# A change to a kernel

A Trainium2 kernel in raw Bass. Each change is traced through the code before it is run; then its result is given, and at the end why.

## The inputs

From the reference program:

~~~python
D_MODEL = 2048
BATCH = 1
SEQ = 256
DEPTH = 2
EPS = 1e-6
M_WIDTH = D_MODEL // 4
M_HEAD_DIM = 128
M_HEADS = M_WIDTH // M_HEAD_DIM
M_CHUNK = 128
M_CONV = 4
S_WIDTH = D_MODEL // 4
S_GROUP = 16
S_GROUPS = S_WIDTH // S_GROUP
S_STATE = 64
S_DT_MIN = 0.001
S_DT_MAX = 0.1
N_WIDTH = D_MODEL - M_WIDTH - S_WIDTH
N_HEAD_DIM = 128
N_HEADS = N_WIDTH // N_HEAD_DIM
N_KV_HEADS = N_HEADS // 4
CMP_BLOCK = 32
CMP_STRIDE = 16
CMP_HIDDEN = N_HEAD_DIM
SLC_BLOCK = 64
SLC_TOPK = 16
WINDOW = 512
Q_BLOCK = 128
ROPE_THETA = 10000.0
NEG_INF = -1e30
FORCED_SCORE = 1e9
D_FF = ((8 * D_MODEL // 3 + 127) // 128) * 128
FFN_CONV = 3
PROJ_SIZES = (2 * M_WIDTH, M_WIDTH, M_WIDTH, M_HEADS, M_HEADS, S_WIDTH, N_WIDTH, 6 * N_KV_HEADS * N_HEAD_DIM, 3 * N_HEADS)
D_PROJ = 4 * M_WIDTH + 2 * M_HEADS + S_WIDTH + N_WIDTH + 6 * N_KV_HEADS * N_HEAD_DIM + 3 * N_HEADS
kernel_name = "hybrid_mlstm_s5_nsa_trunk"
~~~

The reference program's inputs, by name, type and shape:

~~~text
x: float32 [1, 256, 2048]
c: float32 [1, 2048]
positions: int32 [1, 256]
w_ada: float32 [2, 2048, 12288]
b_ada: float32 [2, 12288]
g_pre_mix: float32 [2, 2048]
g_post_mix: float32 [2, 2048]
g_pre_ffn: float32 [2, 2048]
g_post_ffn: float32 [2, 2048]
w_in: float32 [2, 2048, 5152]
w_out: float32 [2, 2048, 2048]
m_conv_w: float32 [2, 4, 1024]
m_conv_b: float32 [2, 1024]
m_i_bias: float32 [2, 4]
m_f_bias: float32 [2, 4]
m_norm_g: float32 [2, 4, 128]
s_lam_re: float32 [2, 32, 64]
s_lam_im: float32 [2, 32, 64]
s_log_dt: float32 [2, 32]
s_b_re: float32 [2, 32, 64, 16]
s_b_im: float32 [2, 32, 64, 16]
s_c_re: float32 [2, 32, 16, 64]
s_c_im: float32 [2, 32, 16, 64]
s_d: float32 [2, 512]
s_w_glu: float32 [2, 512, 512]
s_b_glu: float32 [2, 512]
n_cmp_pos: float32 [2, 2, 32, 128]
n_cmp_w1: float32 [2, 2, 4096, 128]
n_cmp_w2: float32 [2, 2, 128, 128]
f_w_up: float32 [2, 2048, 11008]
f_conv_w: float32 [2, 3, 5504]
f_conv_b: float32 [2, 5504]
f_w_down: float32 [2, 5504, 2048]
~~~

## The kernel

This version passes the check below. Parts that the changes do not touch are left out, as marked.

~~~python
import numpy as np
import concourse.bass as bass
from concourse import mybir
from concourse.alu_op_type import AluOpType as ALU
from contextlib import ExitStack
F32 = mybir.dt.float32
F32R = mybir.dt.float32r
I32 = mybir.dt.int32
ACT = mybir.ActivationFunctionType
AX = mybir.AxisListType
P = 128
D, SEQ, DEPTH = 2048, 256, 2
EPS = 1e-6
KT = D // P
TT = SEQ // P
# ... lines 16 to 20 left out
SQ = ST // UT
SC = 2 * S_GROUP
SL = 4
# ... lines 24 to 29 left out
DFF = ((8 * D // 3 + 127) // 128) * 128
FT = DFF // P
# ... lines 32 to 40 left out
CH = KT * P // 2
KH = KT // 2
RING = 5
SPLIT = 4
# ... lines 45 to 49 left out
C_CMP = 82
N_CMP = 8
C_OUT = C_CMP + N_CMP
C_UP = C_OUT + 2 * KT
C_DOWN = C_UP + 4 * FT
CHUNKS = C_DOWN + 2 * FT
BODY = 20
S_OUT = C_CMP
S_UP = S_OUT + 2 * KT
S_DOWN = S_UP + 4 * FT
NS = S_DOWN + 2 * FT
# ... lines 61 to 63 left out
NXS = 2 * KT + FT
FREE = 5
T_O, T_U, T_Q, T_KV, T_QK, T_V = 0, 4, 8, 16, 28, 36
# ... lines 67 to 74 left out
K_OUT = (*range(8, KT), *range(4, 8), *range(4))
# ... lines 76 to 80 left out
def _ring_places():
    split, raw, at = [], [], 0
# ... lines 83 to 100 left out
UC = 1024
UNITS = 6 * D // UC
UG = UC // P
UCH = KT
# ... lines 105 to 128 left out
def trunk(nc, x, c_cols, pos, consts, aux_d, ada_d, ada_b, glu_d, stream, out):
    with ExitStack() as ctx:
        def sb(name, shape, dt=F32):
            return ctx.enter_context(nc.sbuf_tensor(name, shape, dt))
        xs = sb("xs", [P, TT, D])
        at_xs = nc.sbuf_base - TT * D * 4
        side = nc.alloc_sbuf_tensor_at("side", [P, TT * D], F32, offset=at_xs, align_bytes=32)
        scratch = sb("scratch", [P, 2 * KT * SEQ])
        at = nc.sbuf_base - 2 * KT * SEQ * 4
        hT = nc.alloc_sbuf_tensor_at("hT", [P, KT, 2, SEQ], F32R, offset=at, align_bytes=32)
        hT_hi, hT_lo = hT[:, :, 0, :], hT[:, :, 1, :]
        mix = sb("mix", [P, NMIX, SEQ])
        ring = sb("ring", [P, RING, CH])
        w_hi = sb("w_hi", [P, SPLIT, CH], F32R)
        at_hi = nc.sbuf_base - SPLIT * CH * 4
        w_lo = sb("w_lo", [P, SPLIT, CH], F32R)
        at_lo = nc.sbuf_base - SPLIT * CH * 4
        x_hi = sb("x_hi", [P, 2, SEQ], F32R)
# ... lines 147 to 149 left out
        x_lo = sb("x_lo", [P, 2, SEQ], F32R)
        ff_u = nc.alloc_sbuf_tensor_at("ff_u", [P, 2, SEQ], F32, offset=nc.sbuf_base - 2 * SEQ * 4, align_bytes=32)
        sg24 = nc.alloc_sbuf_tensor_at("sg24", [3 * NH, SEQ], F32, offset=nc.sbuf_base - 2 * SEQ * 4, align_bytes=32)
        ada_w = sb("ada_w", [P, ASLOT, UC])
        ada_acc = sb("ada_acc", [P, 2, UC])
        aux = sb("aux", [P, A_W])
        cst = sb("cst", [P, K_W])
        rope_c = sb("rope_c", [P, SEQ])
        rope_s = sb("rope_s", [P, SEQ])
        mod = sb("mod", [P, 3, KT])
        mod2 = sb("mod2", [P, 3, KT])
        modA = sb("modA", [P, KT])
        gg = sb("gg", [P, KT])
        cs = sb("cs", [P, KT])
        craw = sb("craw", [P, KT])
        stat = sb("stat", [P, 8])
        half_sum = sb("half_sum", [P, 4])
        s5p = sb("s5p", [P, 22, ST])
        apow = sb("apow", [P, 2, ST, SL + 1])
        d_in = nc.dram_tensor("s5_in_w", (DEPTH, 2, 2, P, SH * P), F32).ap()
        d_out = nc.dram_tensor("s5_out_w", (DEPTH, 2, 2, P, SH * P), F32).ap()
        d_own = nc.dram_tensor("s5_own_w", (DEPTH, 2, P, SH * P), F32).ap()
        gates_t = sb("gates_t", [P, TT, 3 * NH])
        gt_d = nc.dram_tensor("gate_rows", (DEPTH, 2, D), F32).ap()
        x_d = nc.dram_tensor("x_kept", (P, TT, D), F32).ap()
        rcol = sb("rcol", [4, 4])
        bcol = sb("bcol", [P, 4, MH])
        att_s = sb("att_s", [P, 2, 16])
        ps = ctx.enter_context(nc.psum_tensor("ps", [P, 8, 512], F32))
        def A(name, a=None, b=None, p=P):
            o, w = A_OFF[name]
            return aux[0:p, o + (a or 0):o + (w if b is None else b)]
        def K(name, a=None, b=None, p=P):
            o, w = K_OFF[name]
            return cst[0:p, o + (a or 0):o + (w if b is None else b)]
        ident, ones = K("ident"), K("ones")
        class Signal:
            def __init__(self, name, per_layer=None):
                self.sem = ctx.enter_context(nc.semaphore(name))
                self.per_layer = per_layer
                self.given = 0
            def by(self, ins, n=1):
                self.given += n
                ins.then_inc(self.sem, n)
                return ins
            def wait(self, eng, l, k):
                eng.wait_ge(self.sem, l * self.per_layer + k)
            def chain(self, eng, l, ins):
                self.by(ins)
                eng.wait_ge(self.sem, self.given)
# ... lines 200 to 206 left out
        w_used = sem("w_used")
# ... lines 208 to 210 left out
        xhi_ready, xlo_ready = sem("xhi_ready"), sem("xlo_ready")
# ... lines 212 to 218 left out
        rms_act = Signal("rms_act", 8)
        rstd = Signal("rstd", 8)
        dve = Signal("dve", DVE_STEPS)
        act = Signal("act", ACT_STEPS)
        x_ready = Signal("x_ready", 4)
        xn_ready = Signal("xn_ready", 4 * XN_PARTS)
        h_tr = Signal("h_tr", 16)
        modA_ready = Signal("modA_ready", 2)
        h_hi = Signal("h_hi", 2 * KT)
        h_tmp = Signal("h_tmp", 2 * (8 - len(H_BY_ACT)))
        h_lo = Signal("h_lo", 16)
        first_done, half_sq = Signal("first_done", 2), Signal("half_sq", 2)
        gg_ready = Signal("gg_ready", 2)
        gt_out, gt_in = sem("gt_out"), sem("gt_in")
        in_ev = Signal("in_ev", NT)
        qk_cv = Signal("qk_cv", 8)
        gate_ev = Signal("gate_ev", 2)
        s5_pd, s5_pa = Signal("s5_pd", 3), Signal("s5_pa", 4)
# ... lines 237 to 264 left out
        m_num, m_inv, m_h, m_ss, m_rs, m_out = (Signal(n, 2) for n in ("m_num", "m_inv", "m_h", "m_ss", "m_rs", "m_out"))
        m_sig, m_qib_ready = Signal("m_sig", 1), Signal("m_qib_ready", 1)
        m_tr = Signal("m_tr", 2)
        ff_tap, ff_conv, ff_gelu, ff_mul = sem("ff_tap"), sem("ff_conv"), sem("ff_gelu"), sem("ff_mul")
        ff_side, ff_sum = sem("ff_side"), sem("ff_sum")
# ... lines 270 to 273 left out
        gt_row = mix[:, W_S5 + 4:W_S5 + 12, :].rearrange("p a b -> p (a b)")
# ... lines 275 to 284 left out
        SP5 = lambda i: s5p[:, i, :]
        xn = mix[:, 0:KT, :].rearrange("p a b -> p (a b)").rearrange("p (t d) -> p t d", t=TT)
        o_gated = mix[:, KT:2 * KT, :].rearrange("p a b -> p (a b)").rearrange("p (t d) -> p t d", t=TT)
# ... lines 288 to 293 stand in the diff
            return (mod2, mod)[n % 2]
        def mod_col(u):
            u = u % UNITS
            m, at = (mod2, (u - 4) * UG) if 4 <= u < 10 else (mod, (u + 2) % UNITS * UG)
            return m[:, :, :].rearrange("p a b -> p (a b)")[:, at:at + UG]
        def mtile(t):
            return mix[:, t, :] if isinstance(t, int) else mix[:, bass.ds(t, 1), :].rearrange("p a b -> p (a b)")
        psf = ps[:, :, :].rearrange("p a b -> p (a b)")
# ... lines 302 to 322 left out
        M_DEN = 16
# ... lines 324 to 328 left out
        def _(sp):
# ... lines 330 to 336 left out
            def load(l, at, src):
                s = at % RING
                before = [q for q in RING_USED if q < at and q % RING == s]
                if at >= RING_OUT + RING:
                    sp.wait_ge(raw_free, l * NS + S_OUT + at - RING_OUT - RING + 1)
                elif before:
# ... lines 343 to 345 left out
                    else:
                        sp.wait_ge(raw_free, l * NS + RING_SPLIT.index(q) + 1)
                elif l:
                    sp.wait_ge(raw_free, l * NS - RING + s + 1)
                else:
                    sp.wait_ge(ada_step, max(n for n in range(HEAD_UNITS * UCH) if n % HEAD_SLOTS == s) + 1)
                to = ring[:, s, :]
                if at in RING_RAW[R_GLU:]:
                    to = to.rearrange("p (k n) -> p k n", k=4)
                sp.dma_start(to, src).then_inc(ring_full[s], 16)
# ... lines 356 to 369 left out
            for l in range(DEPTH):
# ... lines 371 to 388 left out
                with sp.Fori(7, CYCLES) as cyc:
                    for s in range(RING):
                        at = sp.snap(cyc * RING + (l * CHUNKS + C_OUT + s))
                        sp.wait_ge(raw_free, cyc * RING + (l * NS + S_OUT + s - RING + 1))
# ... lines 393 to 400 left out
        def _(pool):
            def wait(sem_, value):
                value = value if isinstance(value, int) else pool.to_reg(value)
                pool.wait_ge(c_in, 16)
                pool.wait_ge(sem_, value)
            def bias(u, a, red):
# ... lines 407 to 430 left out
            for l in range(DEPTH):
# ... lines 432 to 480 left out
                if l < DEPTH - 1:
                    wait(w_used, l * NS + S_DOWN + 1)
                    pool.dma_start(aux[:, :], aux_d[l + 1, :, :]).then_inc(aux_in, 16)
        @block.tensor
        def _(pe):
# ... lines 486 to 489 left out
            def reduce_unit(u, a, free, bank=7, col=0):
# ... lines 491 to 493 left out
                for k in range(UG):
                    m = pe.matmul(ps[:, bank, col + k:col + k + 1], ada_acc[:, a, k * P:(k + 1) * P], ones[:, 0:1], start=True, stop=True)
# ... lines 496 to 506 left out
            def first_proj(l):
                for half in range(2):
                    for b in range(4 * half, 4 * half + 4):
                        for n in range(2):
                            if b == 4 * half:
                                split_ready(l * NS + (2 + half if n else half))
                            if n or b == 0:
                                h_lo.wait(pe, l, min(b + n + 1, 8))
                            for k in (2 * b, 2 * b + 1):
                                ks = slice(k % KH * P, (k % KH + 1) * P)
                                for p, (w, h) in enumerate(((w_hi, hT_hi), (w_hi, hT_lo), (w_lo, hT_hi))):
                                    m = pe.matmul(ps[:, n, 0:SEQ], w[:, 2 * n + half, ks], h[:, k, :],
                                                  start=k == 0 and p == 0, stop=k == KT - 1 and p == 2)
                            if b % 4 == 3 and n == 0:
                                m.then_inc(w_used, 1)
                m.then_inc(w_used, 2)
            def proj(l, c, bank):
                for half in range(2):
                    split_ready(l * NS + c + half)
                    s = (c + half) % SPLIT
                    for kk in range(KH):
                        k = half * KH + kk
                        ks = slice(kk * P, (kk + 1) * P)
                        for p, (w, h) in enumerate(((w_hi, hT_hi), (w_hi, hT_lo), (w_lo, hT_hi))):
# ... lines 531 to 541 stand in the diff
                        for p, (xx, w) in enumerate(((x_hi, w_hi), (x_hi, w_lo), (x_lo, w_hi))):
# ... lines 543 to 549 stand in the diff
                    for j in range(2):
                        if t == 0:
                            pe.wait_ge(xlo_ready, x0 + j + 1)
                        for half in range(2):
                            if t == 0:
                                split_ready(n + 2 * j + half)
# ... lines 556 to 562 stand in the diff
                    if t == 0:
                        first_done.by(m)
            pe.wait_ge(cst_in, 16)
            for u in range(4):
                reduce_unit(u, u % 2, u)
            for l in range(DEPTH):
# ... lines 569 to 755 left out
                for n, t in enumerate(ORDER):
# ... lines 757 to 793 left out
                    if n == MB_TILE:
                        glu_z.wait(pe, l, 4)
                        mg_d.wait(pe, l, 2)
                        for ck in range(2):
                            pe.transpose(ps[:, 7, 4 * ck:4 * ck + 4], rows(3, ck * P, (ck + 1) * P), K("ident", 0, 4, 4))
                        m_row.wait(pe, l, 1)
                        for ck in range(2):
                            m = pe.transpose(ps[:, 7, 8 + 4 * ck:12 + 4 * ck], rows(0, ck * P, (ck + 1) * P), K("ident", 0, 4, 4))
# ... lines 802 to 819 left out
                def piece(j):
                    half = j // KT
                    c = S_OUT + j
                    pe.wait_ge(xlo_ready, l * NXS + j + 1)
                    split_ready(l * NS + c)
                    for t in range(TT):
                        ts_ = slice(t * P, (t + 1) * P)
                        for p, (xx, w) in enumerate(((x_hi, w_hi), (x_hi, w_lo), (x_lo, w_hi))):
                            for b in range(2):
                                m = pe.matmul(ps[:, 4 * t + 2 * half + b, :], xx[:, j % 2, ts_],
                                              w[:, c % SPLIT, b * 512:(b + 1) * 512],
                                              start=j % KT == 0 and p == 0, stop=j == KT - 1 and p == 2)
                    m.then_inc(w_used, 1)
# ... lines 833 to 846 stand in the diff
                                m.then_inc(w_used, 1)
                        if t == 0:
                            first_done.by(m)
                def m_sums(ck, num, den):
                    for h in range(MH):
                        hs, col = slice(h * P, (h + 1) * P), slice(M_DEN + h, M_DEN + h + 1)
                        pe.matmul(ps[:, num, hs], m_swb[ck][:, hs], vm[:, ck, h, :], start=True, stop=ck == 0)
                        m = pe.matmul(ps[:, den, col], m_swb[ck][:, hs], ones[:, 0:1], start=True, stop=ck == 0)
                        if ck:
                            pe.matmul(ps[:, num, hs], m_qib[:, hs], m_C[:, hs], start=False, stop=True)
                            m = pe.matmul(ps[:, den, col], m_qib[:, hs], m_n[:, h:h + 1], start=False, stop=True)
# ... lines 858 to 880 left out
                for h in range(MH):
                    hs = slice(h * P, (h + 1) * P)
# ... lines 883 to 895 left out
                piece(3)
                piece(4)
                m_back(1, 2)
# ... lines 899 to 905 stand in the diff
                for a in range(N_OUT[l]):
                    reduce_unit(U_OUT[l] + a, a, U_OUT[l], 0, a * UG)
                pe.wait_ge(mod_ready, l * UNITS + 10)
                norm_transposes(l, 1)
                def first_up():
                    for half in range(2):
                        for b in range(4 * half, 4 * half + 4):
                            for n in range(2):
                                if b == 4 * half:
                                    split_ready(l * NS + S_UP + (2 + half if n else half))
                                if b == 0:
                                    pe.wait_ge(ff_sum, l * (FREE + 2 * FT) + n + 1)
                                if n or b == 0:
                                    h_lo.wait(pe, l, 8 + min(b + n + 1, 8))
                                s = (S_UP + 2 * n + half) % SPLIT
                                for k in (2 * b, 2 * b + 1):
                                    ks = slice(k % KH * P, (k % KH + 1) * P)
                                    pe.matmul(ps[:, n, :], w_hi[:, s, ks], hT[:, k, :, :], start=k == 0, stop=False)
                                    m = pe.matmul(ps[:, n, SEQ:2 * SEQ], w_lo[:, s, ks], hT_hi[:, k, :],
                                                  start=False, stop=k == KT - 1)
                                if b % 4 == 3 and n == 0:
                                    m.then_inc(w_used, 1)
                    m.then_inc(w_used, 2)
                def wide_proj(n, c, bank, free):
                    for half in range(2):
                        split_ready(n + half)
                        if half == 0:
                            pe.wait_ge(ff_sum, free)
                        s = (c + half) % SPLIT
                        for kk in range(KH):
                            k = half * KH + kk
                            ks = slice(kk * P, (kk + 1) * P)
                            pe.matmul(ps[:, bank, :], w_hi[:, s, ks], hT[:, k, :, :], start=k == 0, stop=False)
                            m = pe.matmul(ps[:, bank, SEQ:2 * SEQ], w_lo[:, s, ks], hT_hi[:, k, :],
                                          start=False, stop=k == KT - 1)
                        m.then_inc(w_used, 1)
                def up(i, k):
                    for col in range(2):
                        c = S_UP + 4 * k + 2 * col
                        wide_proj(l * NS + i * BODY + c, c, (2 * k + col) % FREE,
                                  l * (FREE + 2 * FT) + i * 10 + (2 * k + col + 1))
                first_up()
                for k in range(1, 5):
                    up(0, k)
                reduce_unit(U_UP[l], 0, U_UP[l])
                with pe.Fori(1, N_UP[l]) as i:
                    for k in range(5):
                        up(i, k)
                    reduce_unit(i + U_UP[l], 0, i + U_UP[l])
                if N_UP[l] < 8:
                    with pe.Fori(N_UP[l], 8) as i:
                        for k in range(5):
# ... lines 958 to 967 stand in the diff
                    for k in range(10):
                        down(i, k)
                down(4, 0)
                last_to_tokens(l, (l + 1) * NS - 4, (l + 1) * NXS - 2, NS - 4, FT - 2)
        @block.scalar
        def _(s):
            s.wait_ge(c_in, 16)
            s.activation(cs[:, :], craw[:, :], ACT.Silu).then_inc(cs_ready, 1)
            for n, dst in enumerate((rope_s, rope_c)):
# ... lines 977 to 979 left out
            def apart(sem_, value):
                value = value if isinstance(value, int) else s.to_reg(value)
                s.wait_ge(c_in, 16)
                s.wait_ge(sem_, value)
            for l in range(DEPTH):
                def w_head(c, i=0, used=True, l=l):
                    at = ring_place(c)
                    s.wait_ge(ring_full[at % RING], i * (BODY // RING * 16) + ring_count(l, at))
# ... lines 988 to 998 stand in the diff
                            x_ready.wait(s, l, n - 2 + t + 1)
                        src = xs[:, t, :]
                    else:
                        if t == 0:
                            first_done.wait(s, l, n // 2 + 1)
                        else:
                            s.wait_ge(w_used, l * NS + (S_UP if n == 1 else NS))
                        src = psf[:, t * D:(t + 1) * D]
                    if n == 1:
                        rms_act.by(s.activation(junk[:, D // 2:D], src[:, D // 2:D], ACT.Square, accum_out=stat[:, t:t + 1]))
                        bias = half_sum[:, 2 + t:3 + t]
                    else:
                        rms_act.by(s.activation(junk, src, ACT.Square, accum_out=stat[:, t:t + 1]))
                        bias = K("eps")
                    rms_act.wait(s, l, 2 * n + t + 1)
                    rstd.by(s.activation(stat[:, 2 + t:3 + t], stat[:, t:t + 1], ACT.Sqrt, bias=bias, scale=1.0 / D))
                def first_half(t):
                    if t == 0:
                        s.wait_ge(w_used, l * NS + S_OUT + KT)
                    half_sq.by(s.activation(junk[:, 0:D // 2], psf[:, t * D:t * D + D // 2], ACT.Square,
                                            accum_out=half_sum[:, t:t + 1]))
                    half_sq.wait(s, l, t + 1)
                    act.chain(s, l, s.activation(half_sum[:, 2 + t:3 + t], half_sum[:, t:t + 1], ACT.Identity,
                                                 bias=K("eps"), scale=1.0 / D))
                def joint(n, l, c):
                    rms(2 * n + 1, 0)
                    if c is not None:
# ... lines 1026 to 1028 left out
                    if c is not None:
# ... lines 1030 to 1033 left out
                def h_evac(n):
                    modA_ready.wait(s, l, n + 1)
                    for b in range(8):
                        h_tr.wait(s, l, 8 * n + b + 1)
                        for k in (2 * b, 2 * b + 1):
                            src = ps[:, b, k % 2 * SEQ:(k % 2 + 1) * SEQ]
                            if b in H_BY_ACT:
                                s.activation(h_t[:, k, :], src, ACT.Identity, bias=modw(n + 1)[:, 1, k:k + 1],
                                             scale=modA[:, k:k + 1])
                            h_hi.by(s.activation(hT_hi[:, k, :], src, ACT.Identity, bias=modw(n + 1)[:, 1, k:k + 1],
                                                 scale=modA[:, k:k + 1]))
# ... lines 1045 to 1047 left out
                def gate_spread(n):
                    s.wait_ge(gt_out, (2 * l + n + 1) * 16)
                    s.dma_start(gt_row, gt_d[l, n, :].partition_broadcast(P)).then_inc(gt_in, 16)
# ... lines 1051 to 1056 left out
                def in_tile(n):
                    s.wait_ge(w_used, l * NS + 2 * n + 2)
                    t, bank = ORDER[n], n % 2
                    src = ps[:, bank, 0:SEQ]
# ... lines 1061 to 1065 left out
                    elif T_QK <= t < T_V:
                        at = A_OFF["m_conv_w"][0] + 4 * (t - T_QK) + 3
# ... lines 1068 to 1071 left out
                    else:
# ... lines 1073 to 1075 left out
                        if n2 is not None:
                            to = rp_buf(n2)[:, t - ROPE_TILES[n2], :]
# ... lines 1078 to 1096 left out
                def in_weights(ut):
# ... lines 1098 to 1103 left out
                    to = slice(ut % 2 * 512, ut % 2 * 512 + 512)
                    s.dma_start(d_in[l, :, ut // 2, :, to].rearrange("r p x -> p r x"), pw_in).then_inc(st_in, 16)
                def out_weights(ut):
# ... lines 1107 to 1109 left out
                    to = slice(ut % 2 * 512, ut % 2 * 512 + 512)
# ... lines 1111 to 1113 left out
                def own_weights(ut):
# ... lines 1115 to 1118 left out
                    src = ps[0:SC, 4, :].rearrange("p (j x) -> p j x", j=SQ)
# ... lines 1120 to 1126 left out
                def s5_gelu(h):
                    raw_used.wait(s, l, R_OUT + 3 * h + 3)
                    y = ps[:, 6 - h, :].rearrange("p (u q n) -> p u q n", u=2, q=SQ)
                    for q in range(SQ):
                        to = mix[SC * q:SC * (q + 1), T_U + 2 * h:T_U + 2 * h + 2, :].rearrange("p a (n s) -> p a n s", s=SL)
# ... lines 1132 to 1134 left out
                def exps(n):
# ... lines 1136 to 1138 left out
                    for h in range(GQ):
                        e = s.activation(pr[:, n % 2, h, 0:nk], pr[:, n % 2, h, 0:nk], ACT.Exp,
                                         bias=att_s[:, n % 2, h:h + 1], accum_out=att_s[:, n % 2, 4 + h:5 + h])
# ... lines 1142 to 1162 left out
                for n in range(NT):
# ... lines 1164 to 1209 left out
                    if n in (ITEM_TILE - 2, ITEM_TILE):
# ... lines 1211 to 1213 left out
                        vt_ev.by(s.activation(vtok[:, a, :, :, :].rearrange("p h s e -> p (h s e)"), ps[:, 4, :], ACT.Copy))
# ... lines 1215 to 1220 left out
                    if n == ITEM_TILE + 1:
                        gate_ev.wait(s, l, 2)
                        act.chain(s, l, s.activation(rows(2), rows(1), ACT.Abs))
                        act.chain(s, l, s.activation(rows(2), rows(2), ACT.Exp, scale=-1.0))
                        mg_a.by(s.activation(rows(2), rows(2), ACT.Ln, bias=1.0))
                    if n == ITEM_TILE + 4:
                        mg_d.wait(s, l, 2)
                        m_row.by(s.activation(rows(0), rows(5), ACT.Exp, scale=-1.0))
                        m_row.by(s.activation(rows(2, P), rows(4, P), ACT.Exp, scale=-1.0, bias=rcol[:, 0:1]))
# ... lines 1230 to 1240 left out
                    if n == MB_TILE:
                        mb_mm.wait(s, l, 1)
                        mb_ev.by(s.activation(bcol[:, :, :].rearrange("p c h -> p (c h)"), ps[:, 7, 0:16], ACT.Copy))
                    if n in (NT - 3, NT - 2):
                        ck = n - NT + 3
                        vt_mm.wait(s, l, 3 + ck)
                        vt_ev.by(s.activation(vm[:, ck, :, :].rearrange("p h e -> p (h e)"), ps[:, 7, :], ACT.Copy))
                def piece(j):
# ... lines 1249 to 1255 stand in the diff
                        hs = slice(h * P, (h + 1) * P)
                        m = s.activation(m_tb[:, hs], ps[:, bank, hs], ACT.Square, scale=m_r[ck][:, h:h + 1],
                                         accum_out=m_ssq[ck][:, h:h + 1])
                    m_ss.by(m)
                    m_ss.wait(s, l, ck + 1)
                    m_rs.by(s.activation(m_q[ck], m_ssq[ck], ACT.Sqrt, bias=K("eps"), scale=1.0 / HD))
                m_dlog.wait(s, l, 1)
                m_exp.by(s.activation(m_dt[0], m_dt[0], ACT.Exp))
                for j in range(2):
                    x_head(j, K_OUT[j])
# ... lines 1266 to 1269 left out
                m_cev.by(s.activation(m_C, ps[:, 7, :], ACT.Copy))
                m_cev.by(s.activation(m_n[:, 0:MH], ps[:, 2, 0:MH], ACT.Copy))
# ... lines 1272 to 1280 left out
                for j in range(5, 2 * KT - 2):
                    if j == KT - 4:
                        m_out.wait(s, l, 2)
# ... lines 1284 to 1287 left out
                joint(0, l, S_UP)
                h_evac(1)
                wo, bo = A_OFF["f_conv_w"][0], A_OFF["f_conv_b"][0]
                def gelu(i, k):
                    t = mtile(i * 5 + k)
                    apart(ff_conv, (l * FT + i * 5 + k) * 2 + 2)
                    s.activation(t, t, ACT.Gelu_apprx_tanh).then_inc(ff_gelu, 1)
                def tap(i, k):
# ... lines 1296 to 1298 left out
                    apart(ff_sum, l * (FREE + 2 * FT) + i * 10 + (FREE + 2 * k + 1))
                    s.activation(mtile(t), ff_a[:, k % 2, :], ACT.Identity, scale=w, bias=b).then_inc(ff_tap, 1)
                def side(i, k, col):
                    if col:
                        apart(ff_mul, l * (FREE + FT) + i * 5 + (FREE + k))
# ... lines 1304 to 1310 stand in the diff
                        gelu(i, k - 1)
                    w_head(c + 1, i)
# ... lines 1313 to 1318 stand in the diff
                    up(0, k, k == 0)
                with s.Fori(1, 8) as i:
# ... lines 1321 to 1340 stand in the diff
                down(4, 0, True)
                gate_spread(1)
                joint(1, l + 1, 0 if l < DEPTH - 1 else None)
        @block.vector
        def _(v):
            def tt(o, a, b, op):
                return v.tensor_tensor(o, a, b, op)
# ... lines 1348 to 1351 left out
            def reduced_angle(step, src, k, r, shifted, scratch):
                step(ts(k, src, TURN, MAGIC, ALU.mult, ALU.add))
                step(ts(k, k, -MAGIC, None, ALU.add, ALU.bypass))
                step(stt(r, k, -PI_1, src, ALU.mult, ALU.add))
# ... lines 1356 to 1370 left out
            pro(ts(mix[:, 0, :], mix[:, 0, :], K("inv_freq"), None, ALU.mult, ALU.bypass))
# ... lines 1372 to 1382 left out
            def ada_finish(u, col, bank=7):
                v.wait_ge(ada_red, u + 1)
                v.tensor_copy(col, ps[:, bank, 0:UG]).then_inc(mod_ready, 1)
            modf = mod[:, :, :].rearrange("p a b -> p (a b)")
# ... lines 1387 to 1406 left out
            for l in range(DEPTH):
                step = lambda ins: dve.chain(v, l, ins)
                def scaled(n, t, l=l):
                    rstd.wait(v, l, 4 * n + t + 1)
                    dve.by(v.reciprocal(stat[:, 4 + t:5 + t], stat[:, 2 + t:3 + t]))
                    v.wait_ge(dve.sem, dve.given)
                    for i in range(XN_PARTS):
                        part = slice(i * D // XN_PARTS, (i + 1) * D // XN_PARTS)
                        xn_ready.by(ts(xn[:, t, part], xs[:, t, part], stat[:, 4 + t:5 + t], None, ALU.mult, ALU.bypass))
# ... lines 1416 to 1418 left out
                def norm_in(n, c):
                    modA_ready.wait(v, l, n + 1)
                    for b in range(8):
# ... lines 1422 to 1424 left out
                        if b not in H_BY_ACT:
# ... lines 1426 to 1428 left out
                            h_tmp.chain(v, l, w)
                        h_lo.by(tt(hT_lo[:, 2 * b:2 * b + 2, :], h_t[:, 2 * b:2 * b + 2, :],
                                   hT_hi[:, 2 * b:2 * b + 2, :].bitcast(F32), ALU.subtract))
                def w_rest(c, i=0, l=l):
# ... lines 1433 to 1441 stand in the diff
                    if t == 0:
                        v.wait_ge(gt_in, (2 * l + 1) * 16)
                    half_sq.wait(v, l, t + 1)
                    gated_out(t, 0, D // 2)
                def residual(n, t):
                    if t == 0:
                        if n == 0:
# ... lines 1449 to 1455 stand in the diff
                    x_ready.by(stt(xs[:, t, :], o_gated[:, t, :], stat[:, 6 + t:7 + t], xs[:, t, :], ALU.mult, ALU.add))
                    x_ready.wait(v, l, 2 * n + t + 1)
                def joint(n, l, c, units, at, gain):
                    residual(n, 0)
# ... lines 1460 to 1462 left out
                    if units is not None:
                        v.wait_ge(ada_red, units + 2)
                        v.tensor_copy(mod2f[:, at * UG:(at + 2) * UG], ps[:, 0, 0:2 * UG]).then_inc(mod_ready, 2)
# ... lines 1466 to 1625 left out
                def qk_conv(n):
                    t = ORDER[n]
                    src, dst = ps[:, n % 2, 0:SEQ], mix[:, t, :]
                    at = A_OFF["m_conv_w"][0] + 4 * (t - T_QK)
# ... lines 1630 to 1736 left out
                def m_gated(ck, bank):
# ... lines 1738 to 1743 left out
                    m_out.by(d)
# ... lines 1745 to 1747 left out
                        ada_chunk(U_OUT[l] + j // UCH, j % UCH, j // UCH)
                    ada_done[0] = min(ada_done[0] + n, N_OUT[l] * UCH)
                def piece(j):
# ... lines 1751 to 1757 stand in the diff
                m_weights(0, 3)
                m_decay(1)
                m_kt.wait(v, l, 1)
                for h in range(MH):
                    hs = slice(h * P, (h + 1) * P)
# ... lines 1763 to 1788 left out
                for j in range(6, 2 * KT - 2):
                    if j == KT - 4:
                        m_out.wait(v, l, 2)
# ... lines 1792 to 1797 left out
                joint(0, l, S_UP, U_OUT[l], 4, "g_pre_ffn")
                v.sem_inc(ff_mul, FREE)
                v.sem_inc(ff_sum, FREE)
                norm_in(1, S_UP)
                wo = A_OFF["f_conv_w"][0]
                def conv(i, k):
                    t = i * 5 + k
                    g = mtile(t)
                    w = aux[:, wo + 3 * t:wo + 3 * t + 3] if isinstance(t, int) else aux[:, bass.ds(t * 3 + wo, 3)]
                    a = ff_a[:, k % 2, :]
                    v.wait_ge(ff_tap, l * FT + i * 5 + (k + 1))
                    for j in (1, 2):
                        if j == 2:
                            v.wait_ge(ff_conv, (l * FT + i * 5 + k) * 2 + 1)
                        stt(g[:, j:SEQ], a[:, 0:SEQ - j], w[:, 2 - j:3 - j], g[:, j:SEQ], ALU.mult,
                            ALU.add).then_inc(ff_conv, 1)
                def gated(i, k):
                    g = mtile(i * 5 + k)
                    v.wait_ge(ff_gelu, l * FT + i * 5 + (k + 1))
                    v.wait_ge(ff_sum, l * (FREE + 2 * FT) + i * 10 + (FREE + 2 * k + 2))
                    tt(g, g, ff_u[:, k % 5 % 2, :], ALU.mult).then_inc(ff_mul, 1)
                def summed(i, k, col):
# ... lines 1820 to 1826 stand in the diff
                        gated(i, k - 1)
                    w_rest(c + 1, i)
# ... lines 1829 to 1834 stand in the diff
                        u = ada + U_UP[l]
                        if k < 4:
                            for j in range(4 * k, 4 * k + 4):
                                ada_chunk(u, j)
                        else:
                            ada_finish(u, to[:, bass.ds((ada - at) * UG, UG)])
                for k in range(5):
                    up(0, k, k == 0, 0)
                with v.Fori(1, min(N_UP[l], 6)) as i:
                    for k in range(5):
                        up(i, k, False, i)
                if N_UP[l] == 8:
                    with v.Fori(6, 8) as i:
                        for k in range(5):
                            up(i, k, False, i, mod2f, 6)
                else:
                    with v.Fori(N_UP[l], 8) as i:
# ... lines 1852 to 1871 stand in the diff
                        for j in range(UCH * N_DOWN[l] * (10 * i + k) // 40, UCH * N_DOWN[l] * (10 * i + k + 1) // 40):
                            ada_chunk(U_DOWN[l] + j // UCH, j % UCH, j // UCH)
                down(4, 0, True)
# ... lines 1875 to 1877 left out
                    for t in range(TT):
                        residual(1, t)
        wrong = [(str(sg.sem), sg.given, sg.per_layer) for sg in every if sg.given != DEPTH * sg.per_layer]
        assert not wrong, wrong
ROPE_TILES = [T_KC, T_KS, T_KW, T_Q, T_Q + 2, T_Q + 4, T_Q + 6]
ROPE_STEPS = (8, 12)
DVE_STEPS, ACT_STEPS = 211, 4
H_BY_ACT = (2, 5, 7)
ROPE_OF = {t + h: n for n, t in enumerate(ROPE_TILES) for h in range(2)}
ROPE_AT = [ORDER.index(t + 1) + 1 for t in ROPE_TILES[1:]]
S5_B = (6, 9, 12, 15)
ITEM_TILE = 27
GT_SLOT = 33
# ... lines 1891 to 1893 left out
def _weights(i):
# ... lines 1895 to 1901 left out
    at = 0
    for c0, n in ((2056, 4), (2568, 8), (3592, 12), (0, 8), (1024, 4), (1536, 4)):
        out[:, at:at + 2 * n] = columns(w_in, c0, n)
        at += 2 * n
    gates = np.zeros((DEPTH, D, P), np.float32)
# ... lines 1907 to 1911 left out
    up = out[:, C_UP:C_DOWN].reshape(DEPTH, FT, 2, 2, P, CH)
    for branch in range(2):
        up[:, :, branch] = columns(i["f_w_up"], branch * DFF, FT).reshape(DEPTH, FT, 2, P, CH)
    out[:, C_DOWN:] = rows(i["f_w_down"], FT)
# ... lines 1916 to 1972 left out
def kernel(**inputs):
# ... lines 1974 to 1976 left out
    ada = i["w_ada"].reshape(DEPTH, UCH, P, UNITS, UC).transpose(0, 3, 1, 2, 4)
# ... lines 1978 to 1995 left out
~~~

## The check

Each version is built for the chip and then run in the instruction-level simulator with its race detector on. The run must end, and the outputs must be finite and agree with the reference within bounds. A version can fail by a data race, a semaphore race, a deadlock, NaN or inf, wrong values, a read of memory that it has not written, or a refusal by the build. The simulator fills memory that was never written with NaN and refuses most reads of bytes that still belong to an earlier tile.

## Change 1, to the kernel above

~~~diff
--- before.py
+++ after.py
@@ -288,6 +288,12 @@
         hflat = scratch[:, 0:2 * D]
         h_t = mix[:, KT:2 * KT, :]
         junk = mix[:, 2 * KT:2 * KT + 8, :].rearrange("p a b -> p (a b)")
+        LAST = 4
+        def x_out(j):
+            k = j - (2 * KT - LAST)
+            if 0 <= k < LAST - 2:
+                return hT_hi[:, k, :], hT_lo[:, k, :]
+            return x_hi[:, j % 2, :], x_lo[:, j % 2, :]
         def raw(n):
             return ring[:, RING_RAW[n] % RING, :]
         def modw(n):
@@ -531,11 +537,13 @@
                             m = pe.matmul(ps[:, bank, 0:SEQ], w[:, s, ks], h[:, k, :],
                                           start=k == 0 and p == 0, stop=k == KT - 1 and p == 2)
                     m.then_inc(w_used, 1)
-            def to_tokens(n, x0, c, k):
-                xs_ = k % 2
+            def to_tokens(n, x0, c, k, summed=None):
+                xs_ = (k + 1) % 2
                 pe.wait_ge(xlo_ready, x0 + 1)
-                for half in range(2):
+                for half in (range(2) if summed is None else (1, 0)):
                     split_ready(n + half)
+                    if summed is not None:
+                        pe.wait_ge(ff_sum, summed if half == 0 else summed - 2)
                     s = (c + half) % SPLIT
                     for t in range(TT):
                         ts_ = slice(t * P, (t + 1) * P)
@@ -543,7 +551,10 @@
                             for b in range(2):
                                 m = pe.matmul(ps[:, 4 * t + 2 * half + b, :], xx[:, xs_, ts_], w[:, s, b * 512:(b + 1) * 512],
                                               start=k == 0 and p == 0, stop=False)
-                    m.then_inc(w_used, 1)
+                    if summed is None:
+                        m.then_inc(w_used, 1)
+                    elif half == 0:
+                        m.then_inc(w_used, 2)
             def last_to_tokens(l, n, x0, c, k):
                 for t in range(TT):
                     ts_ = slice(t * P, (t + 1) * P)
@@ -556,7 +567,7 @@
                             s = (c + 2 * j + half) % SPLIT
                             for p, (xx, w) in enumerate(((x_hi, w_hi), (x_hi, w_lo), (x_lo, w_hi))):
                                 for b in range(2):
-                                    m = pe.matmul(ps[:, 4 * t + 2 * half + b, :], xx[:, (k + j) % 2, ts_],
+                                    m = pe.matmul(ps[:, 4 * t + 2 * half + b, :], xx[:, (k + j + 1) % 2, ts_],
                                                   w[:, s, b * 512:(b + 1) * 512], start=False, stop=j == 1 and p == 2)
                             if t:
                                 m.then_inc(w_used, 1)
@@ -833,14 +844,15 @@
                 def last_pieces():
                     for t in range(TT):
                         ts_ = slice(t * P, (t + 1) * P)
-                        for j in (2 * KT - 2, 2 * KT - 1):
+                        for j in range(2 * KT - LAST, 2 * KT):
                             c = S_OUT + j
+                            hi, lo = x_out(j)
                             if t == 0:
                                 pe.wait_ge(xlo_ready, l * NXS + j + 1)
                                 split_ready(l * NS + c)
-                            for p, (xx, w) in enumerate(((x_hi, w_hi), (x_hi, w_lo), (x_lo, w_hi))):
+                            for p, (xx, w) in enumerate(((hi, w_hi), (hi, w_lo), (lo, w_hi))):
                                 for b in range(2):
-                                    m = pe.matmul(ps[:, 4 * t + 2 + b, :], xx[:, j % 2, ts_],
+                                    m = pe.matmul(ps[:, 4 * t + 2 + b, :], xx[:, ts_],
                                                   w[:, c % SPLIT, b * 512:(b + 1) * 512], start=False,
                                                   stop=j == 2 * KT - 1 and p == 2)
                             if t:
@@ -899,7 +911,7 @@
                 for j in range(5, KT):
                     piece(j)
                 m_out.wait(pe, l, 2)
-                for j in range(KT, 2 * KT - 2):
+                for j in range(KT, 2 * KT - LAST):
                     piece(j)
                 last_pieces()
                 x_ready.wait(pe, l, 1)
@@ -958,10 +970,10 @@
                             up(i, k)
                 for k in range(3):
                     up(8, k)
-                pe.wait_ge(ff_mul, (l + 1) * (FREE + FT))
                 def down(i, k, peeled=False):
                     c = S_DOWN + 2 * k
-                    to_tokens(l * NS + i * BODY + c, l * NXS + i * 10 + (2 * KT + k), c, k if peeled else k + 2)
+                    to_tokens(l * NS + i * BODY + c, l * NXS + i * 10 + (2 * KT + k), c, k if peeled else k + 2,
+                              (l + 1) * (FREE + 2 * FT) if peeled and k == 0 else None)
                 for k in range(10):
                     down(0, k, peeled=True)
                 with pe.Fori(1, 4) as i:
@@ -988,11 +1000,19 @@
                     if used:
                         s.wait_ge(w_used, l * NS + i * BODY + (c - SPLIT + 1))
                     s.activation(w_hi[:, c % SPLIT, :], ring[:, at % RING, :], ACT.Copy).then_inc(hi_ready, 1)
-                def x_head(k, t, used=None):
+                def x_head(k, t, used=None, flip=0):
                     src = mtile(t)
                     if used is not None:
                         apart(w_used, used)
-                    s.activation(x_hi[:, k % 2, :], src, ACT.Copy).then_inc(xhi_ready, 1)
+                    s.activation(x_hi[:, (k + flip) % 2, :], src, ACT.Copy).then_inc(xhi_ready, 1)
+                def x_head_out(j):
+                    if j < 2 * KT - LAST:
+                        apart(w_used, l * NS + S_OUT + j - 1)
+                    elif j < 2 * KT - 2:
+                        m_out.wait(s, l, 2)
+                    else:
+                        apart(w_used, l * NS + S_OUT + j - LAST + 1)
+                    s.activation(x_out(j)[0], mtile(K_OUT[j % KT]), ACT.Copy).then_inc(xhi_ready, 1)
                 def rms(n, t, l=l):
                     if n % 2 == 0:
                         if n or l:
@@ -1249,7 +1269,7 @@
                     if j + AHEAD < 2 * KT:
                         w_head(S_OUT + j + AHEAD)
                     if j + 2 < 2 * KT:
-                        x_head(j, K_OUT[(j + 2) % KT], l * NS + S_OUT + j + 1)
+                        x_head_out(j + 2)
                 def m_root(ck, bank):
                     m_inv.wait(s, l, ck + 1)
                     for h in range(MH):
@@ -1304,7 +1324,7 @@
                     apart(w_used, l * NS + i * BODY + (S_UP + 4 * k + 2 * col + 2))
                     s.activation((ff_a, ff_u)[col][:, k % 2, :], ps[:, (2 * k + col) % FREE, SEQ:2 * SEQ], ACT.Copy
                                  ).then_inc(ff_side, 1)
-                def up(i, k, first=False):
+                def up(i, k, first=False, last=False):
                     c = S_UP + 4 * k + AHEAD
                     w_head(c, i)
                     if not first:
@@ -1313,6 +1333,9 @@
                     side(i, k, 0)
                     w_head(c + 2, i)
                     tap(i, k)
+                    if last:
+                        s.wait_ge(ff_mul, (l + 1) * (FREE + FT) - 1)
+                        x_head(0, 0, flip=1)
                     w_head(c + 3, i)
                     side(i, k, 1)
                 for k in range(5):
@@ -1321,20 +1344,19 @@
                     for k in range(5):
                         up(i, k)
                 for k in range(3):
-                    up(8, k)
+                    up(8, k, last=k == 2)
                 gelu(8, 2)
+                x_head(1, 1, flip=1)
                 s.wait_ge(ff_mul, (l + 1) * (FREE + FT))
-                for k in range(2):
-                    x_head(k, k)
                 gate_row(1)
                 def down(i, k, last=False):
                     c = S_DOWN + 2 * k + AHEAD
                     w_head(c, i)
                     if last:
-                        x_head(k, i * 10 + (k + 2), l * NS + i * BODY + (S_DOWN + 2 * k + 2))
+                        x_head(k, i * 10 + (k + 2), l * NS + i * BODY + (S_DOWN + 2 * k + 2), 1)
                     w_head(c + 1, i)
                     if not last:
-                        x_head(k, i * 10 + (k + 2), l * NS + i * BODY + (S_DOWN + 2 * k + 2))
+                        x_head(k, i * 10 + (k + 2), l * NS + i * BODY + (S_DOWN + 2 * k + 2), 1)
                 with s.Fori(0, 4) as i:
                     for k in range(10):
                         down(i, k)
@@ -1433,9 +1455,14 @@
                     v.wait_ge(hi_ready, l * NS + i * BODY + (c + 1))
                     tt(w_lo[:, c % SPLIT, :], ring[:, ring_place(c) % RING, :], w_hi[:, c % SPLIT, :].bitcast(F32),
                        ALU.subtract).then_inc(raw_free, 1)
-                def x_rest(k, t, n):
+                def x_rest(k, t, n, flip=0):
                     v.wait_ge(xhi_ready, n + 1)
-                    tt(x_lo[:, k % 2, :], mtile(t), x_hi[:, k % 2, :].bitcast(F32), ALU.subtract).then_inc(xlo_ready, 1)
+                    to = (k + flip) % 2
+                    tt(x_lo[:, to, :], mtile(t), x_hi[:, to, :].bitcast(F32), ALU.subtract).then_inc(xlo_ready, 1)
+                def x_rest_out(j):
+                    hi, lo = x_out(j)
+                    v.wait_ge(xhi_ready, l * NXS + j + 1)
+                    tt(lo, mtile(K_OUT[j % KT]), hi.bitcast(F32), ALU.subtract).then_inc(xlo_ready, 1)
                 def gated_out(t, a, b):
                     step(tt(o_gated[:, t, a:b], psf[:, t * D + a:t * D + b], gt_row[:, a:b], ALU.mult))
                 def first_half(t):
@@ -1449,7 +1476,10 @@
                             v.wait_ge(x_back, l * 16 + 16)
                         else:
                             v.wait_ge(gt_in, (2 * l + 2) * 16)
-                    rms_act.wait(v, l, 4 * n + 2 + t + 1)
+                    if t == 0:
+                        first_done.wait(v, l, n + 1)
+                    else:
+                        v.wait_ge(w_used, l * NS + (S_UP if n == 0 else NS))
                     gated_out(t, D // 2 if n == 0 else 0, D)
                     rstd.wait(v, l, 4 * n + 2 + t + 1)
                     step(v.reciprocal(stat[:, 6 + t:7 + t], stat[:, 2 + t:3 + t]))
@@ -1751,7 +1781,7 @@
                     if j + AHEAD < 2 * KT:
                         w_rest(S_OUT + j + AHEAD)
                     if j + 2 < 2 * KT:
-                        x_rest(j, K_OUT[(j + 2) % KT], l * NXS + j + 2)
+                        x_rest_out(j + 2)
                 ns_y.wait(v, l, 4)
                 for j in range(2):
                     x_rest(j, K_OUT[j], l * NXS + j)
@@ -1820,7 +1850,7 @@
                     v.wait_ge(ff_side, l * (2 * FT) + i * 10 + (2 * k + col + 1))
                     o = (ff_a, ff_u)[col][:, k % 2, :]
                     tt(o, o, ps[:, (2 * k + col) % FREE, 0:SEQ], ALU.add).then_inc(ff_sum, 1)
-                def up(i, k, first=False, ada=None, to=modf, at=0):
+                def up(i, k, first=False, ada=None, to=modf, at=0, last=False):
                     c = S_UP + 4 * k + AHEAD
                     w_rest(c, i)
                     if not first:
@@ -1829,6 +1859,8 @@
                     summed(i, k, 0)
                     w_rest(c + 2, i)
                     conv(i, k)
+                    if last:
+                        x_rest(0, 0, l * NXS + 2 * KT, 1)
                     w_rest(c + 3, i)
                     summed(i, k, 1)
                     if ada is not None:
@@ -1852,20 +1884,19 @@
                         for k in range(5):
                             up(i, k)
                 for k in range(3):
-                    up(8, k)
+                    up(8, k, last=k == 2)
                 gated(8, 2)
+                v.wait_ge(ff_mul, (l + 1) * (FREE + FT))
+                x_rest(1, 1, l * NXS + 2 * KT + 1, 1)
                 gate_gain(1, "g_post_ffn")
-                v.wait_ge(ff_mul, (l + 1) * (FREE + FT))
-                for k in range(2):
-                    x_rest(k, k, l * NXS + 2 * KT + k)
                 def down(i, k, last=False):
                     c = S_DOWN + 2 * k + AHEAD
                     w_rest(c, i)
                     if last:
-                        x_rest(k, i * 10 + (k + 2), l * NXS + i * 10 + (2 * KT + k + 2))
+                        x_rest(k, i * 10 + (k + 2), l * NXS + i * 10 + (2 * KT + k + 2), 1)
                     w_rest(c + 1, i)
                     if not last:
-                        x_rest(k, i * 10 + (k + 2), l * NXS + i * 10 + (2 * KT + k + 2))
+                        x_rest(k, i * 10 + (k + 2), l * NXS + i * 10 + (2 * KT + k + 2), 1)
                 for i in range(4):
                     for k in range(10):
                         down(i, k)
~~~

### Trace

1. The hunks, in diff order.
- `x_out(j)`: pieces 28 and 29 get `hT_hi/hT_lo[:, 0..1]`; all others keep `x_hi/x_lo[:, j % 2]`.
- `to_tokens`: slot becomes `(k + 1) % 2`. With `summed`, half 1 runs before half 0, each waits on `ff_sum`, and one `w_used` increment of 2 follows.
- `last_to_tokens`: slot `(k + j + 1) % 2`.
- `last_pieces`: covers 4 pieces; the plain loop stops at 28.
- PE `down`: the `ff_mul` wait goes, and `summed` is passed for the first tile.
- ACT: `x_head` gains `flip`, `x_head_out` is new, `up(8,2)` does `x_head(0,0)` early, `x_head(1,1)` follows `gelu(8,2)`.
- DVE: the mirror forms. `residual` waits on `first_done`/`w_used` instead of `rms_act`.

2. Constants. KT=16, FT=43, S_OUT=82, S_UP=114, S_DOWN=286, NS=372, NXS=75, SPLIT=4, FREE=5. `AHEAD` is left out.

3. Can output pieces overwrite a live operand slot? For j=2..27 the wait is S_OUT+j-1, so piece j-2 is done; the old `S_OUT + j + 1` on j-2 gives the same number. j=30 waits S_OUT+27, so pieces 0..26 are done, and piece 26 was the last reader of `x_hi[:,0]` because 28 moved away. j=31 waits S_OUT+28, covering piece 27, slot 1. `x_lo` is written only after `xhi_ready` at l*NXS+j+1, which inherits these waits. No live slot is overwritten.

4. Are `hT[:,0..1]` free for pieces 28 and 29? They are floats 0..1023 of `scratch`. `m_out.wait(s, l, 2)` precedes the writes, and ACT already passed it at j=12. The placement of the mLSTM temporaries is left out, so what else lives there is not visible. Afterwards `h_evac(1)` rewrites `hT_hi[:,0]` only after `h_tr`, given by transposes that PE issues behind `last_pieces`. The Trainium skill's TensorE page states that matmuls start and complete in program order, so those reads are over.

5. Does holding four pieces deadlock the four weight slots? At t=0 PE needs c = S_OUT+28..31, four distinct slots. `w_head(S_OUT+31)` waits `w_used` ≥ S_OUT+28, given by the plain piece 27. `x_head_out(31)` needs the same value. Both are reachable before any t=1 increment. S_UP's head needs S_OUT+29, given by piece 28 at t=1. ACT's `rms(1,0)` needs only `first_done`, given at the end of t=0. All four pieces are half 1, so `4 * t + 2 + b` is right, and `stop` stays at j=31. After t=1, `w_used` is S_UP as before.

6. First down tile, PSUM. Up tile m uses bank m % 5; the last tiles 81..85 use banks 1, 2, 3, 4, 0. Half 1 writes banks 2, 3, 6, 7 after `ff_sum` ≥ total-2, that is, after tile 83 is summed; tiles 82 and 83 were the last in banks 2 and 3. Half 0 writes 0, 1, 4, 5 after the full total. Bank 7 holds ada reductions; `ada_finish` at i≤7 precedes tile 83's sum in the DVE stream, and the engine is FIFO. Each bank gets `start` at k=0, p=0.

7. First down tile, `w_used`. The increment of 2 comes after half 0. The heads for S_DOWN and S_DOWN+1 wait only for S_DOWN-3 and S_DOWN-2, both given by ups. A head for S_DOWN+4 waits S_DOWN+1 and is satisfied by the later step to +2. Half 0 also needs `summed(8,2,1)`, which depends on up matmuls already issued. No cycle.

8. The early `x_head(0,0,flip=1)` writes `x_hi[:,1]`. `ff_u` lies over `x_lo`; `ff_a`'s declaration is left out, so the stricter case of lying over `x_hi` is tested. Slot 1 was last used by up(8,1). ACT waits `ff_mul` ≥ (l+1)*48-1, meaning tile 41 is gated, which follows its conv and its reads of `ff_a[:,1]` and `ff_u[:,1]`. DVE issued `gated(8,1)` before the conv and `x_rest(0)` of this up, so no cycle. Up(8,2) itself uses slot 0.

9. `x_head(1,1,flip=1)` writes slot 0 after `gelu(8,2)`, which waits for both convs of tile 42. `x_rest(1)` writes `x_lo[:,0]`, over `ff_u[:,0]`, after `ff_mul` reaches the full total, so `gated(8,2)` has completed its read.

10. Parity. Tile t goes to slot (t+1)%2. Tile 2 from `down(0,0)`: slot 1, waiting for S_DOWN+2, when tile 0 is done. A middle one, `down(1,3)`: tile 15, slot 0; PE reads tile 15 at `down(1,5)`, operand k=7, slot 0. Last: tile 41 slot 0 and tile 42 slot 1; `last_to_tokens` with k=41 reads (42)%2=0 and (43)%2=1. `xhi_ready` and `xlo_ready` keep order and totals.

11. `residual`: is the matmul result ready without `rms_act`? For t=0 `first_done` n+1, for t=1 `w_used` at S_UP or NS, each sits on the last matmul of those banks. `gated_out` writes `o_gated`, mix tiles 16..31, while ACT's `junk` starts at tile 32, so the stores do not meet. `rstd` is still waited for before the reciprocal.

12. Can ACT's Square and DVE's multiply now read one PSUM bank together? Yes: both open on `first_done`, and `rms_act.wait` was the ordering line. The skill's PSUM page says such read-read pairs raise a collision on the chip. No byte is written by either side, so data ordering is intact; the question is whether the detector counts two reads. No printed line decides that. This is the riskiest spot.

13. Joint order near the FFN end: ACT gives `xhi_ready` for tile 1 before its full `ff_mul` wait and `gate_row(1)`; DVE does `x_rest(1)`, then `gate_gain`. No mutual wait. New operands are F32R SBUF views of the same `[P, SEQ]` shape as before, legal for TensorE.

14. Weighing: slots, counters and banks close on the printed waits. What remains is the read-read bank overlap of step 12, which a detector keyed to conflicting writes would let through, and the unseen residents of `scratch`. The riskiest new write, `x_hi[:,1]` during up(8,2), is closed by `s.wait_ge(ff_mul, (l + 1) * (FREE + FT) - 1)`. A pass is the likelier forecast, with a bank conflict as the main alternative.

Verdict before the run: it passes the check (chance of passing: 66 in 100).

### Result

The version failed with a data race.

~~~text
PsumBankConflict: PSUM bank conflict (core 0): DVE READ(ps) and the earlier Activation READ(ps) both use PSUM bank 2, partitions 0-31, and nothing orders them: the earlier instruction is Activation instruction #453 and engine DVE is only synchronized with Activation instructions through #452.
Prior Instruction I-13394 : ACT Activation wait:S[first_done]>=1 out=[dt.float32@mix_set+9216:[[14336, 128], [1, 1024]], dt.float32@stat_set:[[8, 128], [1, 1]]] in=[dt.float32@ps_set+1024:[[4096, 128], [1, 1024]], 0, 1, 0] func=ActivationFunctionType.Square  update:S[rms_act]++1
Current Instruction I-17531 : DVE TensorTensor wait:S[first_done]>=1 out=[dt.float32@mix_set+5120:[[14336, 128], [1, 1024]]] in=[dt.float32@ps_set+1024:[[4096, 128], [1, 1024]], dt.float32@mix_set+12288:[[14336, 128], [1, 1024]]] op=AluOpType.mult  update:S[dve]++1
~~~

## Trying a fix

Step 12 found this. Activation #453 is the `Square` of `rms(1, 0)`, the DVE instruction is `gated_out(0, D // 2, D)`; both wait only for `first_done` >= 1 and read bank 2. `residual` needs `rms_act.wait` back for both tokens' halves, since its `w_used` branch has the same slip.

~~~diff
--- before.py
+++ after.py
@@ -1477,8 +1477,5 @@
                         else:
                             v.wait_ge(gt_in, (2 * l + 2) * 16)
-                    if t == 0:
-                        first_done.wait(v, l, n + 1)
-                    else:
-                        v.wait_ge(w_used, l * NS + (S_UP if n == 0 else NS))
+                    rms_act.wait(v, l, 4 * n + 2 + t + 1)
                     gated_out(t, D // 2 if n == 0 else 0, D)
                     rstd.wait(v, l, 4 * n + 2 + t + 1)
~~~

`rms_act` at 4 * n + 2 + t + 1 is given by the `Square` of `rms(2 * n + 1, t)`, which itself waits for the matmuls. The multiply then follows both, in all four residuals of both layers, and no count changes. The remaining risk lies in parts the run had not reached: the reversed first down tile and the early operands over `ff_a` and `ff_u`. A pass is likelier. Chance of passing: 82 in 100.

The patched version passed the check.

The run confirms that the restored `rms_act.wait` line closes the reported race, and the hunks kept beside it drew no further report; none was tested alone. The patched version was not run on a chip.

The patch cures the fault by real order. It gives up the hunk in `residual`, and with it the overlap of DVE's multiply with ACT's Square. A split of both at bank edges could keep some.

The forecast's operands "over `ff_a`" rest on a left-out declaration.

## Why change 1 failed

The deciding rule is on the Trainium skill's PSUM page: two engines in one bank and quadrant must be ordered, reads included.

Before the change, `rms_act.wait(v, l, 4 * n + 2 + t + 1)` held DVE until the joint Square had finished. The later `rstd.wait` is no substitute, since it comes after the multiply.

A chip can meet this fault too. The same page measured ScalarE-read with VectorE-read, their streams made to overlap, raising `PSUM_COLLISION` on 20/20 executes, and says that colliding readers mostly get wrong data.

The trace in hindsight. Step 12 found the exact pair and the removed wait, then let it go. It said "No byte is written by either side, so data ordering is intact" and "No printed line decides that."

The first is wrong as a ground for safety: the PSUM page it cited says colliding reads mostly return wrong data. The second is true of the check as printed, which does not name bank conflicts, but the page names two reads as a fault, and the result shows that the check reports such a pair as a data race.

Step 14 repeated the error by assuming "a detector keyed to conflicting writes". Its claim that "slots, counters and banks close on the printed waits" is false for the banks: no printed wait orders the two reads of banks 2 and 3. The patched version passed with the early operands and the reordered first down tile in place, which agrees with the bank and slot counts of steps 6 and 10.

To carry over. When a change replaces a wait on another engine's PSUM read with a wait on the matmul that feeds both, list the banks and quadrants each engine then reads. Two unordered reads of one bank and quadrant by ScalarE and VectorE are already a fault, with no write needed.
